# A change to a kernel

A Trainium2 kernel in raw Bass. Each change is traced through the code before it is run; then its result is given, and at the end why.

## The inputs

From the reference program:

~~~python
D_MODEL = 1024
BATCH = 1
SEQ = 256
DEPTH = 1
HEAD_DIM = 64
N_BRANCH = 4
BRANCH_WIDTH = D_MODEL // 2
SWA_HEADS = BRANCH_WIDTH // HEAD_DIM
SWA_KV_HEADS = SWA_HEADS // 4
SWA_WINDOW = 128
SWA_BLOCK = 128
CONV_CH = BRANCH_WIDTH
CONV_WIDTH = 31
FOX_HEADS = BRANCH_WIDTH // HEAD_DIM
FOX_QBLOCK = 128
FOX_FGATE_BIAS = 3.0
MOBA_HEADS = BRANCH_WIDTH // HEAD_DIM
MOBA_BLOCK = 256
MOBA_TOPK = 3
MOBA_QCHUNK = 128
D_FF = 2816
FFN_CONV_WIDTH = 3
REL_BUCKETS = 32
REL_MAX_DIST = 128
N_BIAS_HEADS = SWA_HEADS + MOBA_HEADS
EPS = 1e-6
NEG = -1e30
IN_SIZES = (
    SWA_HEADS * HEAD_DIM, SWA_KV_HEADS * HEAD_DIM, SWA_KV_HEADS * HEAD_DIM,
    2 * CONV_CH,
    FOX_HEADS * HEAD_DIM, FOX_HEADS * HEAD_DIM, FOX_HEADS * HEAD_DIM, FOX_HEADS,
    MOBA_HEADS * HEAD_DIM, MOBA_HEADS * HEAD_DIM, MOBA_HEADS * HEAD_DIM,
    N_BRANCH * D_MODEL,
)
D_IN = sum(IN_SIZES)
IN_SPLITS = tuple(int(s) for s in np.cumsum(IN_SIZES)[:-1])
CHUNK = 64
Q_BLOCK = 128
X_HEADS = 4
def setup_inputs(seed=0):
    out = dict(first_inputs(seed))
    for name, value in second_inputs(seed + 1).items():
        if name != "x":
            out[name + "_2"] = value
    return out
def setup_inputs(seed=0):
    import zlib
    import numpy as np
    out = dict(_drawn_inputs(seed))
    spreads = {}
    factors = {'sinks': 3.907,
     'lambda_k2_2': 3.256,
     'xattn_norm_g_2': 5.12,
     'mem_norm_g_2': 5.295,
     'b_gu_2': 47.185,
     'b_down_2': 54.216,
     'final_norm_g_2': 7.928,
     'ffn_norm_g_2': 6.332,
     'b_router_2': 8.0}
    for name, (base, spread) in spreads.items():
        noise = np.random.default_rng([zlib.crc32(name.encode()), seed]).standard_normal(out[name].shape)
        drawn = base * np.exp(spread * noise) if base else spread * noise
        out[name] = __import__('jax').numpy.asarray(drawn.astype(out[name].dtype))
    for name, factor in factors.items():
        out[name] = (out[name] * factor).astype(out[name].dtype)
    return out
~~~

## The kernel

This version passes the check below. Parts that the changes do not touch are left out, as marked.

~~~python
import math
from contextlib import ExitStack
import concourse.bass as bass
import numpy as np
from concourse import mybir
F32 = mybir.dt.float32
F32R = mybir.dt.float32r
I32 = mybir.dt.int32
ALU = mybir.AluOpType
ACT = mybir.ActivationFunctionType
AX = mybir.AxisListType
P = 128
S = 256
TT = S // P
D = 1024
KT = D // P
BR = D // 2
BT = BR // P
HD = 64
SWA_H, KV_H = 8, 2
SWA_WINDOW = 128
FOX_H = MOBA_H = 8
CONV_W = 31
D_FF = 2816
FT = D_FF // P
BUCKETS, MAX_DIST = 32, 128
BIAS_H = SWA_H + MOBA_H
EPS1, EPS2 = 1e-6, 1e-5
NEG = -1e30
DIFF_H, DIFF_V = 4, 128
CHUNK = 64
ROT, THETA = 16, 500000.0
LAM_INIT = 0.8 - 0.6 * math.exp(-0.3 * 0)
X_H, X_HD = 4, 256
POOL_W = (2, 4, 8, 16)
NE, TOPK = 32, 4
ALPHA, LIMIT = 1.702, 7.0
CAP = 64
OVER = S * TOPK // (CAP + 1)
TOEP = 384
SIZES = dict(qa=512, ka=128, va=128, ub=1024, qc=512, kc=512, vc=512, fc=8, qd=512, kd=512, vd=512, gz=4 * D)
# ... lines 42 to 45 left out
SLOT = 2048
RING = 4
HIGHS = 2
AREAS = 29480
SMALL = 1848
def shape_constants():
# ... lines 52 to 59 left out
    for head in range(P // HD):
# ... lines 61 to 70 left out
    parts["iota2"] = np.tile(np.arange(CAP), (P, 2))
# ... lines 72 to 98 left out
    def __init__(self, handle):
        self.handle, self.count = handle, 0
def tokens(after):
    if isinstance(after, tuple) and after and isinstance(after[0], Signal):
        return [after]
    return [t for a in after for t in tokens(a)]
class Queue:
    def __init__(self, done):
        self.done, self.items, self.seen = done, [], {}
    def waits(self, after):
        need = {}
        for s, v in tokens(after):
            if self.seen.get(s, 0) < v:
                need[s] = max(need.get(s, 0), v)
        self.seen.update(need)
        return [(s.handle, v) for s, v in need.items()]
    def __call__(self, emit, after=()):
        self.done.count += 1
        self.items.append((self.waits(after), emit, self.done.handle, 1))
        return (self.done, self.done.count)
    def matmuls(self, products, after=()):
        for n, (out, lhs, rhs, start, stop, own) in enumerate(products):
            def emit(e, out=out, lhs=lhs, rhs=rhs, start=start, stop=stop):
                return e.matmul(out, lhs, rhs, start=start, stop=stop, skip_group_check=True)
            waits = self.waits([after if n == 0 else (), own])
            last = n == len(products) - 1
            self.items.append((waits, emit, self.done.handle if last else None, 1))
        self.done.count += 1
        return (self.done, self.done.count)
    def transposes(self, pairs, ident, after=()):
        for n, (out, src) in enumerate(pairs):
            def emit(e, out=out, src=src):
                return e.transpose(out, src, ident)
            last = n == len(pairs) - 1
            self.items.append((self.waits(after if n == 0 else ()), emit, self.done.handle if last else None, 1))
        self.done.count += 1
        return (self.done, self.done.count)
    def load(self, signal, transfers, after=()):
        for n, (dst, src) in enumerate(transfers):
            def emit(e, dst=dst, src=src):
                return e.dma_start(dst, src(e) if callable(src) else src)
            self.items.append((self.waits(after if n == 0 else ()), emit, signal.handle, 16))
            signal.count += 16
        return (signal, signal.count)
class Split:
    def __init__(self, hi, lo):
        self.hi, self.lo = hi, lo
    def __getitem__(self, where):
        return Split(self.hi[where], self.lo[where])
def thrice(out, lhs, rhs, start, stop, after):
    return [(out, lhs.hi, rhs.hi, start, False, after), (out, lhs.hi, rhs.lo, False, False, ()),
            (out, lhs.lo, rhs.hi, False, stop, ())]
class Buffer:
    def __init__(self, ap, signal=None):
        self.ap, self.landed, self.free, self.held = ap, signal, [], False
class Pool:
    def __init__(self, buffers):
        self.idle = list(buffers)
    def take(self):
        b = self.idle.pop(0)
        assert not b.held
        b.held = True
        return b
    def release(self, b, readers):
        b.free, b.held = [readers], False
        self.idle.append(b)
def interleave(*stages):
    live = [iter(s) for s in stages]
    while live:
        for s in list(live):
            try:
                next(s)
            except StopIteration:
                live.remove(s)
def hybrid_moe_program(nc, a, out, const_cols):
    ctx = ExitStack()
    with ctx:
        def sem(name):
            return Signal(ctx.enter_context(nc.semaphore(name)))
        byte_at, f32r_areas = {}, {}
        def sb(name, n, parts=P, dt=F32):
            at = -(-nc.sbuf_base // 32) * 32
            t = ctx.enter_context(nc.sbuf_tensor(name, [parts, n], dt))
            byte_at[t.name], f32r_areas[t.name] = at, []
            return t
        def rounded(ap):
            t, n = ap.tensor, ap.shape[1]
            at = ap.offset % t.shape[1]
            over = nc.alloc_sbuf_tensor_at(f"{t.name}_f32r_{len(f32r_areas[t.name])}", [P, n], F32R,
                                           offset=byte_at[t.name] + 4 * at)
            f32r_areas[t.name].insert(0, (at, n, over))
            return ap
        def f32r(ap):
            part, at = divmod(ap.offset, ap.tensor.shape[1])
            first, n, over = next(r for r in f32r_areas[ap.tensor.name] if r[0] <= at < r[0] + r[1])
            return bass.AP(over, part * n + at - first, [[n, ap.ap[0][1]], *ap.ap[1:]])
        n_const = sum(w for _, w in const_cols.values())
        const_sb = sb("const_sb", n_const)
        cols_sb = sb("cols_sb", 4 * P)
# ... lines 198 to 202 left out
        arena = sb("arena", arena_n)
        flag_sb = ctx.enter_context(nc.sbuf_tensor("flag_sb", [P, 32], I32))
        pos_i = ctx.enter_context(nc.sbuf_tensor("pos_i", [P, S], I32))
        bank_t = [ctx.enter_context(nc.psum_tensor(f"bank{i}", [P, 512], F32)) for i in range(8)]
        banks = Pool([Buffer(t) for t in bank_t])
        diag_dram = nc.dram_tensor("diag_dram", (BIAS_H, TOEP), F32).ap()
        def C(name, p0=0, p1=P):
            at, w = const_cols[name]
            return const_sb[p0:p1, at:at + w]
        ident, ones = C("ident"), C("ones")
        pe, act, dve, pool = (Queue(sem(n)) for n in ("pe_done", "act_done", "dve_done", "pool_done"))
        sp = Queue(sem("sp_unused"))
        def fence():
            return [(q.done, q.done.count) for q in (pe, act, dve, pool) if q.done.count]
        def tt(o, x, y, op, after=()):
            return dve(lambda e: e.tensor_tensor(o, x, y, op), after)
        def ts(o, x, s1, op1, s2=None, op2=None, after=()):
            if op2 is None:
                return dve(lambda e: e.tensor_scalar(o, x, s1, None, op1), after)
            return dve(lambda e: e.tensor_scalar(o, x, s1, s2, op1, op2), after)
        def stt(o, x, s, y, op1, op2, after=()):
            return dve(lambda e: e.scalar_tensor_tensor(out=o, in0=x, scalar=s, in1=y, op0=op1, op1=op2), after)
        def af(o, x, f, after=(), **k):
            return act(lambda e: e.activation(o, x, f, **k), after)
        def recip(o, x, after=()):
            return dve(lambda e: e.reciprocal(o, x), after)
        def neg_max(o, x, after=()):
            return dve(lambda e: e.tensor_reduce(o, x, AX.X, ALU.max, negate=True), after)
        def evac(o, x, after, on):
            if on is act:
                return af(o, x, ACT.Copy, after)
            return dve(lambda e: e.tensor_copy(o, x), after)
        free_at = [0]
        def area(n, *dims):
            at = free_at[0]
            free_at[0] += n
            assert free_at[0] <= AREAS, free_at[0]
            return arena[:, at:at + n]
        def tiles(ap, n):
            return ap.rearrange("p (n s) -> p n s", n=n)
        def slot(i):
            return arena[:, AREAS + i * SLOT:AREAS + (i + 1) * SLOT]
        slots = [0]
        def grow(ap, free):
            b = Buffer(rounded(ap), sem(f"slot{slots[0]}_loaded"))
            b.free = free
            slots[0] += 1
            return b
# ... lines 251 to 254 left out
        ahead, depth = {}, [1]
        def split_ahead(q, made, steps):
            place, got = ahead[q][-depth[0]], []
            for n, (emit, after) in enumerate(steps):
                made.count += 1
                q.items.insert(place + n, ([(s.handle, v) for s, v in tokens(after)], emit, made.handle, 1))
                got.append((made, made.count))
            ahead[q] = [ahead[q][1] + len(steps), len(q.items)]
            return got
        def unit(transfers, split=True):
            b = ring.take()
            b.token = sp.load(b.landed, [(v(b.ap), src) for v, src in transfers], after=b.free)
            if split:
                b.high = highs.take()
                parts = [(f32r(b.high.ap[:, c:c + SLOT // 2]), f32r(b.ap[:, c:c + SLOT // 2]), b.ap[:, c:c + SLOT // 2])
                         for c in (0, SLOT // 2)]
                r = split_ahead(act, hi_made, [(lambda e, hi=hi, full=full: e.activation(hi, full, ACT.Copy),
                                                [b.token, b.high.free]) for hi, _, full in parts])
                b.halves = split_ahead(dve, lo_made, [
                    (lambda e, hi=hi, lo=lo, full=full: e.tensor_tensor(lo, full, hi, ALU.subtract), [b.token, rh])
                    for rh, (hi, lo, full) in zip(r, parts)])
            return b
        def weights_of(u, view):
            return Split(view(f32r(u.high.ap)), view(f32r(u.ap)))
        def release_unit(u, readers):
            highs.release(u.high, readers)
            ring.release(u, readers)
        def split_tile(hi, x, after):
            hi, lo = f32r(hi), f32r(x)
            r = af(hi, x, ACT.Copy, after)
            return tt(lo, x, hi, ALU.subtract, [after, r])
        def both(hi, lo):
            return Split(f32r(hi), f32r(lo))
        def columns(w, c0, n=256):
            return unit([(lambda s: s[:, 0:KT * n].rearrange("p (k n) -> p k n", k=KT),
                          w[:, c0:c0 + n].rearrange("(k p) n -> p k n", p=P))])
        def small_load(name, dst, src, queue=act, after=()):
            return queue.load(sem(name), [(dst, src)], after)
        x = tiles(x_sb[:, :], KT)
        h = tiles(rounded(h_sb[:, :]), KT)
        xin = area(2 * D).rearrange("p (t d) -> p t d", t=TT)
        first_cols = 4 * P
        first_loaded = small_load("first_loaded", const_sb[:, 0:first_cols], a["consts"][:, 0:first_cols], queue=sp)
        x_loaded = small_load("x_loaded", xin, a["x"][0].rearrange("(t p) d -> p t d", p=P), queue=sp)
        rest_loaded = small_load("rest_loaded", const_sb[:, first_cols:], a["consts"][:, first_cols:], queue=sp)
        const_loaded = [first_loaded, rest_loaded]
        rows_in = [
            [("ln1_g", a["ln1_g"][0], 8), ("b_gate", a["b_gate"][0], 32), ("conv_b", a["conv_b"][0], 4),
             ("conv_ln_g", a["conv_ln_g"][0], 4), ("conv_ln_b", a["conv_ln_b"][0], 4), ("ln2_g", a["ln2_g"][0], 8),
             ("ffn_b", a["ffn_conv_b"][0], 44), ("final_g", a["final_g"], 8)],
            [("tap0", a["ffn_conv_w"][0, 0], 44), ("tap1", a["ffn_conv_w"][0, 1], 44),
             ("attn_g", a["attn_norm_g_2"][0], 8), ("xattn_g", a["xattn_norm_g_2"][0], 8),
             ("mem_g", a["mem_norm_g_2"][0], 8), ("ffn_g", a["ffn_norm_g_2"][0], 8)],
            [("tap2", a["ffn_conv_w"][0, 2], 44), ("pool_scale", a["pool_scale_2"][0], 4),
             ("subln", a["subln_g_2"][0], 1)],
            [("conv_w", a["conv_w"][0], CONV_W * BT)],
        ]
        rows_sb = area(4 * P)
        col_at, rows_loaded = {}, []
        for t, group in enumerate(rows_in):
            r = 0
            s = sem(f"rows{t}_loaded")
            for name, src, n in group:
                flat = src if len(src.shape) == 1 else src.rearrange("a b -> (a b)")
                token = act.load(s, [(rows_sb[r:r + n, t * P:(t + 1) * P], flat.rearrange("(r p) -> r p", p=P))])
                col_at[name] = t * P + r
                r += n
            rows_loaded.append((token, r))
        def col(name, i=0):
            return cols_sb[:, col_at[name] + i:col_at[name] + i + 1]
        sm_at = [0]
        def small(n, p1=P):
            at = sm_at[0]
            sm_at[0] += -(-n // 8) * 8
            assert sm_at[0] <= SMALL
            return small_sb[0:p1, at:at + n]
        relb = small(BIAS_H, BUCKETS + 1)
        relb_ones = dve(lambda e: e.memset(relb, 1.0))
        relb_loaded = small_load("relb_loaded", relb[0:BUCKETS, :], a["rel_bias"], after=relb_ones)
        bfg = small(1, FOX_H)
        bfg_loaded = small_load("bfg_loaded", bfg, a["b_fgate"][0].rearrange("(h o) -> h o", o=1))
        sinks = small(SWA_H)
        sinks_loaded = small_load("sinks_loaded", sinks, a["sinks"][0:1, :].broadcast_to([P, SWA_H]))
        wfc = rounded(small(KT * FOX_H)).rearrange("p (k n) -> p k n", k=KT)
        w_in = a["w_in"][0]
        wfc_loaded = small_load("wfc_loaded", wfc,
                                w_in[:, OFF["fc"]:OFF["fc"] + FOX_H].rearrange("(k p) n -> p k n", p=P))
        lams = small(4 * HD)
        lam_sem = sem("lam_loaded")
        for i, n in enumerate(("lambda_q1_2", "lambda_k1_2", "lambda_q2_2", "lambda_k2_2")):
            lam_loaded = act.load(lam_sem, [(lams[:, i * HD:(i + 1) * HD], a[n][0:1, :].broadcast_to([P, HD]))])
        wrt = small(KT * NE).rearrange("p (k n) -> p k n", k=KT)
        wrt_loaded = small_load("wrt_loaded", wrt, a["w_router_2"][0].rearrange("(k p) n -> p k n", p=P))
        brt = small(NE)
        brt_loaded = small_load("brt_loaded", brt, a["b_router_2"][0:1, :].broadcast_to([P, NE]))
        pos_loaded = small_load("pos_loaded", pos_i[:, :], a["positions_2"][0:1, :].broadcast_to([P, S]))
        def turn(dst, src, ready):
            got = []
            for k in range(0, KT, 2):
                b = banks.take()
                done = pe.transposes([(b.ap[:, j * S + t * P:j * S + (t + 1) * P], src[:, t, (k + j) * P:(k + j + 1) * P])
                                      for j in range(2) for t in range(TT)], ident, after=[ready, first_loaded, b.free])
                got.append(evac(dst[:, k:k + 2, :], b.ap[:, :].rearrange("p (n s) -> p n s", n=2), done,
                                act if k % 4 else dve))
                banks.release(b, got[-1])
            return [got[k // 2] for k in range(KT)]
        eps_col = {}
        def inverse_root(mean, eps, done, dst):
            r = af(dst, mean, ACT.Sqrt, [done, eps_ready], bias=eps_col[eps])
            return recip(dst, dst, r)
        def sqrt_table():
            return af(spare[0:1, 0:1], ones[0:1, 0:1], ACT.Sqrt, first_loaded)
        rstd_free = [()]
        class Norm:
            def __init__(self, src, gain, eps, dst, dst_free=(), hi=None):
                self.src, self.gain, self.eps, self.dst, self.dst_free, self.hi = src, gain, eps, dst, dst_free, hi
                self.bank, self.squared, self.summed = banks.take(), [], 0
            def squares(self, k, n, ready, on=None):
                o, i = self.dst[:, k:k + n, :], self.src[:, k:k + n, :]
                if on is act or (on is None and (k // n) % 2):
                    r = af(o, i, ACT.Square, [ready, self.dst_free], scale=D ** -0.5)
                else:
                    r = stt(o, i, 1.0 / D, i, ALU.mult, ALU.mult, [ready, self.dst_free])
                self.squared += [r] * n
            def sums(self):
                new = range(self.summed, len(self.squared))
                self.done = pe.matmuls([(self.bank.ap[:, 0:S], ones, self.dst[:, k, :], k == 0, k == KT - 1,
                                         self.squared[k]) for k in new], after=[self.bank.free, first_loaded])
                self.summed = len(self.squared)
            def apply(self, out=None):
                rstd = rstd_sb[:, 0:S]
                root = inverse_root(self.bank.ap[:, 0:S], self.eps, [self.done, rstd_free[0]], rstd)
                banks.release(self.bank, root)
                got, lag, dst, hi = [], 2, self.dst if out is None else out, self.hi
                for k in range(KT + lag):
                    if k < KT:
                        got.append(stt(dst[:, k, :], self.src[:, k, :], col(self.gain, k), rstd, ALU.mult, ALU.mult,
                                       [root, cols_ready]))
                        rstd_free[0] = got[-1]
                    if hi is not None and k >= lag:
                        got[k - lag] = split_tile(hi[:, k - lag, :], dst[:, k - lag, :], [got[k - lag], self.dst_free])
                return got
        def rms(src, ready, gain, eps, dst, dst_free=(), hi=None):
            norm = Norm(src, gain, eps, dst, dst_free, hi)
            for k in range(0, KT, 2):
                norm.squares(k, 2, ready[k:k + 2])
            sqrt_table()
            norm.sums()
            return norm.apply()
        def project(u, act_in, ready, take, n=2):
            w = weights_of(u, lambda s: s.rearrange("p (k n) -> p k n", k=KT))
            b = banks.take()
            prods = []
            for j in range(n):
                for k in range(KT):
                    prods += thrice(b.ap[:, j * S:(j + 1) * S], w[:, k, j * P:(j + 1) * P], act_in[:, k, :],
                                    k == 0, k == KT - 1, [ready[k], u.halves[2 * k // KT]])
            done = pe.matmuls(prods, after=b.free)
            release_unit(u, done)
            banks.release(b, take(b.ap[:, 0:n * S].rearrange("p (n s) -> p n s", n=n), done))
        def project_tokens(u, act_in, ready, take, n=256):
            w = weights_of(u, lambda s: s.rearrange("p (k n) -> p k n", k=KT))
            b = banks.take()
            done = pe.matmuls([m for t in range(TT) for k in range(KT)
                               for m in thrice(b.ap[:, t * n:(t + 1) * n], act_in[:, k, t * P:(t + 1) * P],
                                               w[:, k, :], k == 0, k == KT - 1, [ready[k], u.halves[2 * k // KT]])],
                              after=b.free)
            release_unit(u, done)
            banks.release(b, take(b.ap[:, 0:TT * n].rearrange("p (t n) -> p t n", t=TT), done))
# ... lines 424 to 433 left out
        b = banks.take()
        for t, (token, r) in enumerate(rows_loaded):
            done = pe.transposes([(b.ap[:, t * P:t * P + r], rows_sb[0:r, t * P:(t + 1) * P])], ident[0:r, 0:r],
                                 after=[token, first_loaded])
        cols_ready = []
        for t, (_, r) in enumerate(rows_loaded):
# ... lines 440 to 460 left out
        fox_l, fox_rt = area(2 * S), area(2 * S)
        def fox_pair(rows, head):
            p0 = 32 * (head // 2)
            return rows[p0:p0 + 2, (head % 2) * S:(head % 2 + 1) * S]
        diag_sb = [area(TOEP)[0:n, :] for n in (SWA_H, MOBA_H)]
        b, b2 = banks.take(), banks.take()
# ... lines 467 to 477 left out
        toep_pool = Pool([Buffer(toep_a[:, i * S:(i + 1) * S], sem(f"toep{i}_loaded")) for i in range(8)])
        def toeplitz(head):
            t = toep_pool.take()
            src = bass.AP(diag_dram.tensor, head * TOEP, [[1, P], [1, S]])
            t.token = pool.load(t.landed, [(t.ap, src)], after=[stored, x_ready, t.free])
            return t
        def forget_gate():
# ... lines 485 to 505 left out
            return pool.load(s, [(fox_pair(fox_l, n)[0:1, :], zz[n:n + 1, :]) for n in range(FOX_H)] +
                             [(fox_pair(fox_rt, n)[1:2, :], ez[n:n + 1, :]) for n in range(FOX_H)],
                             after=[r, r2, one, one2])
        def keep(dst, on, scale=None, also=None):
            def take(src, done):
                if scale is not None:
                    r = af(dst, src, ACT.Copy, [done, cut_at], scale=scale) if on is act else \
                        ts(dst, src, scale, ALU.mult, after=[done, cut_at])
                else:
                    r = evac(dst, src, [done, cut_at], on)
                if also is not None:
                    also.append(r)
                return r
            return take
        made = {n: [] for n in ("qa", "ka", "va", "qc", "kc", "vc", "qd", "kd", "vd", "pad", "up", "uq", "uk", "uv")}
# ... lines 521 to 552 left out
        PARTS = (slice(0, 256), slice(256, 384))
# ... lines 554 to 572 left out
        neg_ready = ts(neg_sinks, sinks, -1.0, ALU.mult, after=sinks_loaded)
        def attend(e, ready, values, out_ap, out_free):
            b = banks.take()
            done = pe.transposes([(b.ap[:, 0:128], e.ap[:, 256:384]), (b.ap[:, 128:256], e.ap[:, 0:128]),
                                  (b.ap[:, 256:384], e.ap[:, 128:256])], ident, after=[ready, b.free])
            score_pool.release(e, done)
            p = prob_pool.take()
            got = evac(p.ap, b.ap[:, 0:384], [done, p.free, cut_at], act)
            banks.release(b, got)
            yield
            done = pe.matmuls([(out_ap, values(0), p.ap[:, 0:256], True, False, ()),
                               (out_ap[:, 128:256], values(1), p.ap[:, 256:384], False, True, ())],
                              after=[got, out_free])
            prob_pool.release(p, done)
            yield done
        def normalize(e, r, sm):
            for i, c in enumerate(PARTS):
                r = ts(e.ap[:, c], e.ap[:, c], sm[:, i:i + 1], ALU.mult, after=r)
            return r
        def head_scores(bank, q, k, extra, after):
            prods = []
            for c, qs, ks, hs in ((PARTS[0], slice(128, 256), slice(0, 256), slice(0, 256)),
                                  (PARTS[1], slice(0, 128), slice(0, 128), slice(128, 256))):
                prods.append((bank.ap[:, c], q[:, qs], k[:, ks], True, False, ()))
                for n, (l, r) in enumerate(extra(qs, ks, hs)):
                    prods.append((bank.ap[:, c], l, r, False, n == len(extra(qs, ks, hs)) - 1, ()))
            return pe.matmuls(prods, after=[bank.free, after])
# ... lines 600 to 647 left out
        PAD = CONV_W - 1
# ... lines 649 to 657 left out
                def take(src, done):
                    t = tanh_pool.take()
                    r = af(t.ap, src[:, 1, :], ACT.Tanh, [done, t.free, cut_at], scale=0.5)
                    r = stt(glu[:, c, PAD:PAD + S], t.ap, 1.0, src[:, 0, :], ALU.add, ALU.mult, [r, zero])
                    tanh_pool.release(t, r)
                    made["pad"].append(r)
                    return r
# ... lines 665 to 705 left out
        def gates():
            for i in range(16):
                def take(src, done):
                    for j in range(2):
                        r = af(gate[:, 2 * i + j, :], src[:, j, :], ACT.Tanh, [done, half_ready, cut_at],
                               bias=half_b[:, 2 * i + j:2 * i + j + 1], scale=0.5)
                        gate_ready[2 * i + j] = r
                    return r
                project(columns(w_in, OFF["gz"] + i * 256), hs, h_ready, take)
                yield
# ... lines 716 to 731 left out
        def split_branch(n):
            hi, full = yt_hi[:, BT * n:BT * (n + 1), :], yt[:, BT * n:BT * (n + 1), :]
            hi, lo = f32r(hi), f32r(full)
            r = af(hi, full, ACT.Copy, [y_ready[BT * n:BT * (n + 1)], att_end])
            r = pool(lambda e: e.tensor_tensor(lo, full, hi, ALU.subtract), r)
            y_ready[BT * n:BT * (n + 1)] = [r] * BT
# ... lines 738 to 809 left out
        def add_residual(w, src, ready, norm, scale=None):
            got = []
            for i in range(4):
                def take(ps, done):
                    xs = x[:, 2 * i:2 * i + 2, :]
                    if scale is None:
                        r = tt(xs, ps, xs, ALU.add, done)
                    else:
                        r = stt(xs, ps, scale, xs, ALU.mult, ALU.add, done)
                    got.extend([r, r])
                    return r
# ... lines 821 to 847 left out
        r = af(lamv[:, 0:2], lamv[:, 0:2], ACT.Exp, r)
        r = tt(lamv[:, 2:3], lamv[:, 0:1], lamv[:, 1:2], ALU.subtract, r)
        lam_ready = ts(lamv[:, 2:3], lamv[:, 2:3], LAM_INIT, ALU.add, after=r)
        sine, cosine, turns, posf = (arena[:, i * S:(i + 1) * S] for i in range(4))
# ... lines 852 to 862 left out
        rc = af(cosine, posf, ACT.Sin, r, scale=0.5)
        rc = tt(cosine, cosine, cosine, ALU.mult, rc)
        rot_ready = [rs, ts(cosine, cosine, -2.0, ALU.mult, 1.0, ALU.add, after=rc)]
        convolved = []
        def ff_product(i, t, tv, ready):
            q = th_pool.take()
            r = af(q.ap, tv[:, 0, :], ACT.Tanh, [ready, q.free, ff_start], scale=0.5)
            r = stt(q.ap, q.ap, 1.0, tv[:, 0, :], ALU.add, ALU.mult, r)
            r = tt(ff[:, i, :], q.ap, tv[:, 1, :], ALU.mult, r)
            th_pool.release(q, r)
            uf_pool.release(t, r)
            full, hi, lo = ff[:, i, :], ffs.hi[:, i, :], ffs.lo[:, i, :]
            r = pool(lambda e: e.tensor_copy(hi, full), [r, ff_start])
            ff_ready[i] = pool(lambda e: e.tensor_tensor(lo, full, hi, ALU.subtract), r)
        w_up = a["w_up"][0]
        depth[0] = 2
        for i in range(FT):
# ... lines 880 to 882 left out
            def take(src, done):
                t = uf_pool.take()
                tv = t.ap.rearrange("p (n s) -> p n s", n=2)
                for j in range(2):
                    f = j * FT + i
                    r0 = af(tv[:, j, :], src[:, j, :], ACT.Identity, [done, t.free, ff_start, cols_ready],
                            bias=col("ffn_b", f), scale=col("tap2", f))
                r = r0
                for lag, tap in ((1, "tap1"), (2, "tap0")):
                    for j in range(2):
                        f = j * FT + i
                        r = stt(tv[:, j, lag:S], src[:, j, 0:S - lag], col(tap, f), tv[:, j, lag:S], ALU.mult, ALU.add, r)
                convolved.append((i, t, tv, r))
                return r
            project(u, hs, h_ready, take)
            if i:
                ff_product(*convolved[i - 1])
# ... lines 900 to 924 left out
        x_ready = norm.apply(out=x)
        next(memory)
        block2 = fence()
        norm = Norm(x, "attn_g", EPS2, h, block2, h_hi)
# ... lines 929 to 931 left out
        norm.sums()
        next(memory)
        h_ready = norm.apply()
        gate0 = free_at[0] = qkv0 - 32 * S
        up, uq, uk = (tiles(area(BT * S), BT) for _ in range(3))
        uv = area(TT * BR).rearrange("p (t n) -> p t n", t=TT)
        mix, mix_hi = (tiles(rounded(area(KT * S)), KT) for _ in range(2))
        score_pool = Pool([Buffer(area(384)) for _ in range(4)])
# ... lines 940 to 943 left out
        assert free_at[0] <= AREAS - 5 * SLOT
        w_in2 = a["w_in_2"][0]
        def rotate(dst, i, ready):
            b = banks.take()
            done = pe.matmuls([(b.ap[:, 0:S], C("rot"), dst[:, i, :], True, True, ready)], after=b.free)
            r1 = tt(dst[:, i, :], dst[:, i, :], cosine, ALU.mult, [done, rot_ready])
            t = rot_tmp.take()
            r2 = tt(t.ap, b.ap[:, 0:S], sine, ALU.mult, [done, rot_ready, t.free])
            banks.release(b, r2)
            r = tt(dst[:, i, :], dst[:, i, :], t.ap, ALU.add, [r1, r2])
            rot_tmp.release(t, r)
            return r
        rot_tmp = Pool([Buffer(arena[:, (4 + i) * S:(5 + i) * S]) for i in range(2)])
        rotated = {"uq": [()] * BT, "uk": [()] * BT}
        for i in range(2):
            project(columns(w_in2, BR + i * 256), hs, h_ready,
                    keep(uq[:, 2 * i:2 * i + 2, :], act, HD ** -0.5, made["uq"]))
            project(columns(w_in2, 2 * BR + i * 256), hs, h_ready,
                    keep(uk[:, 2 * i:2 * i + 2, :], dve, None, made["uk"]))
            if i:
                next(memory)
            for j in range(2 * i, 2 * i + 2):
                rotated["uq"][j] = rotate(uq, j, made["uq"][i])
                rotated["uk"][j] = rotate(uk, j, made["uk"][i])
        def values_and_pool():
            for i in range(2):
                project_tokens(columns(w_in2, 3 * BR + i * 256), h_in, in_ready,
                               keep(uv[:, :, i * 256:(i + 1) * 256], act, None, made["uv"]))
                yield
            for i in range(2):
                project(columns(w_in2, i * 256), h_in, in_ready, keep(up[:, 2 * i:2 * i + 2, :], act, None, made["up"]))
                yield
            yield from pooling()
        h_in, in_ready = hs, h_ready
        mix_ready = [()] * KT
        def pooling():
            M = 16
            two = [arena[:, 6 * S + i * (M + S):6 * S + (i + 1) * (M + S)] for i in range(2)]
            wp = unit([(lambda s: s[:, 0:BT * P].rearrange("p (g n) -> p g n", g=BT),
                        a["w_pool_2"][0].rearrange("g p n -> p g n"))], split=False)
            wpv = wp.ap[:, 0:BT * P].rearrange("p (g n) -> p g n", g=BT)
            zero = [dve(lambda e, t=t: e.memset(t[:, 0:M], 0.0), block2) for t in two]
            b = None
            r = ()
            for g, win in enumerate(POOL_W):
                u = up[:, g, :]
                r = dve(lambda e, u=u: e.tensor_copy(two[0][:, M:M + S], u), [made["up"], zero, r])
                cur = 0
                for i in range(g + 1):
                    s, d = two[cur], two[1 - cur]
                    r = tt(d[:, M:M + S], s[:, M:M + S], s[:, M - 2 ** i:M - 2 ** i + S], ALU.add, r)
                    cur = 1 - cur
                s, d = two[cur], two[1 - cur]
                r = stt(d[:, M:M + S], s[:, M:M + S], 1.0 / win, u, ALU.mult, ALU.subtract, r)
                r = tt(d[:, M:2 * M], s[:, M:2 * M], C("invc")[:, g * M:(g + 1) * M], ALU.mult, r)
                r = tt(d[:, M:2 * M], d[:, M:2 * M], u[:, 0:M], ALU.subtract, r)
                b = banks.take()
                done = pe.matmuls([(b.ap[:, 0:S], wpv[:, g, :], d[:, M:M + S], True, True, ())],
                                  after=[r, b.free, wp.token])
                r = ts(mix[:, g, :], b.ap[:, 0:S], col("pool_scale", g), ALU.mult, after=[done, block2])
                banks.release(b, r)
                mix_ready[g] = split_tile(mix_hi[:, g, :], mix[:, g, :], [r, block2])
                yield
            ring.release(wp, done)
        def diff(heads):
            for head in heads:
                maps = []
                for m in range(2):
                    stat, bank = stats.take(), banks.take()
                    rows = slice(m * HD, (m + 1) * HD)
                    done = head_scores(bank, uq[rows, head, :], uk[rows, head, :],
                                       lambda qs, ks, hs: [(ident, C("chunk1")[:, hs])],
                                       [rotated["uq"][head], rotated["uk"][head]])
                    e, r, sm = softmax(bank, done, stat)
                    maps.append((e, r, sm, stat))
                (e0, r0, s0, st0), (e1, r1, s1, st1) = maps
                r = ts(s1, s1, lamv[:, 2:3], ALU.mult, after=[r1, lam_ready])
                for i, c in enumerate(PARTS):
                    r = ts(e1.ap[:, c], e1.ap[:, c], s1[:, i:i + 1], ALU.mult, after=r)
                    r = stt(e0.ap[:, c], e0.ap[:, c], s0[:, i:i + 1], e1.ap[:, c], ALU.mult, ALU.subtract, [r, r0])
                stats.release(st0, r)
                stats.release(st1, r)
                score_pool.release(e1, r)
                yield
                ob = banks.take()
                for step in attend(e0, [r, made["uv"]], lambda kb: uv[:, kb, head * P:(head + 1) * P],
                                   ob.ap[:, 0:S], ob.free):
                    if step is None:
                        yield
                    else:
                        done = step
                o = mix[:, BT + head, :]
                r = evac(o, ob.ap[:, 0:S], [done, block2], dve)
                banks.release(ob, r)
                t = rot_tmp.take()
                r2 = af(t.ap, o, ACT.Square, [r, t.free], scale=DIFF_V ** -0.5)
                b = banks.take()
                done = pe.matmuls([(b.ap[:, 0:S], ones, t.ap, True, True, ())], after=[r2, b.free])
                root = inverse_root(b.ap[:, 0:S], EPS2, done, t.ap)
                banks.release(b, root)
                r = stt(o, o, col("subln"), t.ap, ALU.mult, ALU.mult, root)
                r = ts(o, o, 1.0 - LAM_INIT, ALU.mult, after=r)
                mix_ready[BT + head] = split_tile(mix_hi[:, BT + head, :], o, [r, block2])
                rot_tmp.release(t, r)
                yield
        interleave(values_and_pool(), diff((0, 2)), diff((1, 3)))
        norm = Norm(x, "xattn_g", EPS2, h, fence(), h_hi)
        x_ready = add_residual(a["w_out_2"][0], both(mix_hi, mix), mix_ready, norm)
        h_ready = norm.apply()
        for _ in range(2):
            next(memory)
        cq, co = memt, mix
        cq_ready, co_ready = [], [()] * KT
        before = fence()
        cut_at = before
        for i in range(4):
            project(columns(a["w_cq_2"][0], i * 256), hs, h_ready,
                    keep(cq[:, 2 * i:2 * i + 2, :], act, X_HD ** -0.5, cq_ready))
        wide = [Buffer(arena[:, gate0 + i * 512:gate0 + (i + 1) * 512]) for i in range(4)]
        es, ps = Pool(wide[0:2]), Pool(wide[2:4])
        def cross(heads):
            for head in heads:
                stat, bank, e = stats.take(), banks.take(), es.take()
                prods = []
                for t in range(TT):
                    for d in range(2):
                        f = 2 * head + d
                        prods.append((bank.ap[:, t * S:(t + 1) * S], cq[:, f, t * P:(t + 1) * P], ck[:, f, :],
                                      d == 0, d == 1, ()))
# ... lines 1073 to 1082 left out
                stats.release(stat, r)
                yield
                b = banks.take()
                done = pe.transposes([(b.ap[:, kb * S + t * P:kb * S + (t + 1) * P],
                                       e.ap[:, t * S + kb * P:t * S + (kb + 1) * P])
                                      for kb in range(2) for t in range(TT)], ident, after=[r, b.free])
                es.release(e, done)
                p = ps.take()
                got = evac(p.ap, b.ap[:, :], [done, p.free, before], act)
                banks.release(b, got)
                yield
                ob = banks.take()
                done = pe.matmuls([(ob.ap[:, d * S:(d + 1) * S], cv[:, kb, head * X_HD + d * P:head * X_HD + (d + 1) * P],
                                    p.ap[:, kb * S:(kb + 1) * S], kb == 0, kb == 1, ())
                                   for d in range(2) for kb in range(2)], after=[got, ob.free, cv_ready])
                ps.release(p, done)
                r = evac(co[:, 2 * head:2 * head + 2, :], ob.ap[:, :].rearrange("p (n s) -> p n s", n=2), [done, before], dve)
                banks.release(ob, r)
                r = split_tile(mix_hi[:, 2 * head:2 * head + 2, :], co[:, 2 * head:2 * head + 2, :], [r, before])
                co_ready[2 * head] = co_ready[2 * head + 1] = r
                yield
        interleave(memory, cross((0, 2)), cross((1, 3)))
        for m in (memx_a, memn_a):
# ... lines 1106 to 1116 left out
        x_tok = area(TT * D).rearrange("p (t d) -> p t d", t=TT)
        def turn_back(dst, src, ready):
            got = []
            for t in range(TT):
                for q in range(2):
                    b = banks.take()
                    done = pe.transposes([(b.ap[:, j * P:(j + 1) * P], src[:, 4 * q + j, t * P:(t + 1) * P])
                                          for j in range(4)], ident, after=[ready, b.free])
                    got.append(evac(dst[:, t, q * 512:(q + 1) * 512], b.ap[:, :], [done, moe0], act))
                    banks.release(b, got[-1])
            return got
        htok_ready = turn_back(h_tok, h, h_ready)
        xtok_ready = turn_back(x_tok, x, x_ready)
        def expert_table(n=NE):
            return area(TT * n).rearrange("p (t n) -> p t n", t=TT)
# ... lines 1132 to 1134 left out
        scal = area(16)
        r = tt(logit, b.ap[:, 0:TT * NE].rearrange("p (t n) -> p t n", t=TT),
               brt.rearrange("p (o n) -> p o n", o=1).broadcast_to([P, TT, NE]), ALU.add, [done, brt_loaded, moe0])
        banks.release(b, r)
        for t in range(TT):
            r0 = dve(lambda e, t=t: e.max(top8[:, t, :], logit[:, t, :]), r)
        r = r0
        def spread(columns):
            return columns.broadcast_to([P, TT, NE])
        per_token = scal[:, 0:3 * TT].rearrange("p (n t o) -> p n t o", n=3, o=1)
        left, shift, total = (per_token[:, n, :, :] for n in range(3))
        least = spread(top8[:, :, TOPK - 1:TOPK])
        shifted = tt(shift_x, logit, spread(top8[:, :, 0:1]), ALU.subtract, r)
        ex = af(gates_x, shift_x, ACT.Exp, shifted)
        r = tt(mask, logit, least, ALU.is_gt, r)
        rt = tt(tmp, logit, least, ALU.is_equal, r)
        r = dve(lambda e: e.tensor_reduce(left, mask, AX.X, ALU.add), r)
# ... lines 1152 to 1207 left out
        def expert_weights(src_gu, src_dn):
            gu = [unit([(lambda s: s, src_gu(k))], split=False) for k in range(KT)]
            dn = [unit([(lambda s: s.rearrange("p (k n) -> p k n", k=2), src_dn(k))], split=False) for k in range(KT // 2)]
            return gu, dn
# ... lines 1212 to 1276 left out
            def scatter():
                fin = pe.matmuls([(y_acc[2 * t + c].ap[:, :], st.ap[c * CAP:(c + 1) * CAP, t * P:(t + 1) * P],
                                   y.ap[c * CAP:(c + 1) * CAP, :], False, last, ()) for t in range(TT) for c in range(2)],
                                 after=[r, st_ready])
                yb_p.release(y, fin)
                seT_p.release(st, fin)
                return fin
            return result, scatter
        def pick_expert(e):
            return pick(lambda t: pos_x[:, t, e:e + 1], lambda t: gates_x[:, t, e:e + 1], [pos_ready, gates_ready])
# ... lines 1287 to 1291 left out
            def between(e=e):
                if scatter is not None:
                    scatter()
                else:
                    pe.matmuls([(y_acc[2 * t + c].ap[:, :], gates_e[:, t * P:(t + 1) * P],
                                 bdn[:, c * 512:(c + 1) * 512], True, False, ()) for t in range(TT) for c in range(2)],
                               after=[ge_ready, bdn_loaded, [y.free for y in y_acc]])
                return pick_expert(e + 1) if e + 1 < NE else None
# ... lines 1300 to 1307 left out
        T = tbl[:, 0:64].rearrange("p (t n) -> p t n", t=TT)
# ... lines 1309 to 1343 left out
            def own(e, n=n):
                if n not in owner_of:
                    owner_of[n] = e.value_load(flag_sb[0:1, 1 + n:2 + n], min_val=0, max_val=NE - 1)
                return owner_of[n]
# ... lines 1348 to 1388 left out
        def _(e):
            run(e, sp.items)
        @block.gpsimd
        def _(e):
            run(e, pool.items)
        @block.scalar
        def _(e):
            run(e, act.items)
        @block.tensor
        def _(e):
            run(e, pe.items)
        @block.vector
        def _(e):
            run(e, dve.items)
INPUTS = ["x", "ln1_g", "w_in", "b_gate", "b_fgate", "sinks", "conv_w", "conv_b", "conv_ln_g", "conv_ln_b", "w_br",
# ... lines 1404 to 1408 left out
def kernel(**inputs):
# ... lines 1410 to 1416 left out
    a = {name[3:]: nc.dram_tensor(name, v.shape, mybir.dt.from_np(v.dtype), kind="ExternalInput").ap()
         for name, v in arrays.items()}
    out = nc.dram_tensor("out", (1, S, D), F32, kind="ExternalOutput").ap()
# ... lines 1420 to 1423 left out
~~~

## The check

Each version is built for the chip and then run in the instruction-level simulator with its race detector on. The run must end, and the outputs must be finite and agree with the reference within bounds. A version can fail by a data race, a semaphore race, a deadlock, NaN or inf, wrong values, a read of memory that it has not written, or a refusal by the build. The simulator fills memory that was never written with NaN and refuses most reads of bytes that still belong to an earlier tile. The race detector takes semaphore waits and drains, with what follows from them, as order. Queue order serves between TensorE's matmuls and transposes, except in the row-tile case below; on another engine it does not order a compute instruction's write after an earlier compute instruction's read, whatever the distance. It also counts as data races, when nothing orders them, two engines on one PSUM bank and 32-partition quadrant, reads included; two matmuls from different row tiles of one tiling mode into one bank and quadrant; and two Pool instructions in which different Q7 cores both read or both write the same 16 partitions, the cores being counted from each operand's start partition. A wait on an engine's compute instruction covers its earlier compute instructions. Most reads of SBUF or PSUM bytes last written under another tensor's name are refused, padding included.

## Change 1, to the kernel above

~~~diff
--- before.py
+++ after.py
@@ -288,7 +288,7 @@
         def columns(w, c0, n=256):
             return unit([(lambda s: s[:, 0:KT * n].rearrange("p (k n) -> p k n", k=KT),
                           w[:, c0:c0 + n].rearrange("(k p) n -> p k n", p=P))])
-        def small_load(name, dst, src, queue=act, after=()):
+        def small_load(name, dst, src, queue=pool, after=()):
             return queue.load(sem(name), [(dst, src)], after)
         x = tiles(x_sb[:, :], KT)
         h = tiles(rounded(h_sb[:, :]), KT)
@@ -316,7 +316,7 @@
             s = sem(f"rows{t}_loaded")
             for name, src, n in group:
                 flat = src if len(src.shape) == 1 else src.rearrange("a b -> (a b)")
-                token = act.load(s, [(rows_sb[r:r + n, t * P:(t + 1) * P], flat.rearrange("(r p) -> r p", p=P))])
+                token = pool.load(s, [(rows_sb[r:r + n, t * P:(t + 1) * P], flat.rearrange("(r p) -> r p", p=P))])
                 col_at[name] = t * P + r
                 r += n
             rows_loaded.append((token, r))
@@ -342,7 +342,7 @@
         lams = small(4 * HD)
         lam_sem = sem("lam_loaded")
         for i, n in enumerate(("lambda_q1_2", "lambda_k1_2", "lambda_q2_2", "lambda_k2_2")):
-            lam_loaded = act.load(lam_sem, [(lams[:, i * HD:(i + 1) * HD], a[n][0:1, :].broadcast_to([P, HD]))])
+            lam_loaded = pool.load(lam_sem, [(lams[:, i * HD:(i + 1) * HD], a[n][0:1, :].broadcast_to([P, HD]))])
         wrt = small(KT * NE).rearrange("p (k n) -> p k n", k=KT)
         wrt_loaded = small_load("wrt_loaded", wrt, a["w_router_2"][0].rearrange("(k p) n -> p k n", p=P))
         brt = small(NE)
@@ -967,13 +967,15 @@
                 rotated["uk"][j] = rotate(uk, j, made["uk"][i])
         def values_and_pool():
             for i in range(2):
+                project(columns(w_in2, i * 256), h_in, in_ready, keep(up[:, 2 * i:2 * i + 2, :], act, None, made["up"]))
+                yield
+            pools = pooling()
+            for i in range(2):
                 project_tokens(columns(w_in2, 3 * BR + i * 256), h_in, in_ready,
                                keep(uv[:, :, i * 256:(i + 1) * 256], act, None, made["uv"]))
+                next(pools)
                 yield
-            for i in range(2):
-                project(columns(w_in2, i * 256), h_in, in_ready, keep(up[:, 2 * i:2 * i + 2, :], act, None, made["up"]))
-                yield
-            yield from pooling()
+            yield from pools
         h_in, in_ready = hs, h_ready
         mix_ready = [()] * KT
         def pooling():
@@ -983,15 +985,16 @@
                         a["w_pool_2"][0].rearrange("g p n -> p g n"))], split=False)
             wpv = wp.ap[:, 0:BT * P].rearrange("p (g n) -> p g n", g=BT)
             zero = [dve(lambda e, t=t: e.memset(t[:, 0:M], 0.0), block2) for t in two]
-            b = None
+            def gp(o, x, y, op, after):
+                return pool(lambda e: e.tensor_tensor(o, x, y, op), after)
             r = ()
             for g, win in enumerate(POOL_W):
                 u = up[:, g, :]
-                r = dve(lambda e, u=u: e.tensor_copy(two[0][:, M:M + S], u), [made["up"], zero, r])
+                r = pool(lambda e, u=u: e.tensor_copy(two[0][:, M:M + S], u), [made["up"], zero, r])
                 cur = 0
                 for i in range(g + 1):
                     s, d = two[cur], two[1 - cur]
-                    r = tt(d[:, M:M + S], s[:, M:M + S], s[:, M - 2 ** i:M - 2 ** i + S], ALU.add, r)
+                    r = gp(d[:, M:M + S], s[:, M:M + S], s[:, M - 2 ** i:M - 2 ** i + S], ALU.add, r)
                     cur = 1 - cur
                 s, d = two[cur], two[1 - cur]
                 r = stt(d[:, M:M + S], s[:, M:M + S], 1.0 / win, u, ALU.mult, ALU.subtract, r)
~~~

### Trace

**Step 1. The hunks, in order.**
- Hunk 1: the default queue of `small_load` goes from `act` to `pool`, each load keeping its own semaphore.
- Hunk 2: the row loads into `rows_sb`, semaphores `rows0_loaded` to `rows3_loaded`, move to `pool`.
- Hunk 3: the four lambda loads on `lam_loaded` move to `pool`.
- Hunk 4: `values_and_pool` emits the two `up` projections first. Then come two trips, each of one `uv` projection and one `next(pools)`, then the rest of `pooling`.
- Hunk 5: in `pooling`, the copy into `two[0]` and the doubling adds move from `dve` to `pool`, the adds through `gp`; `b = None` goes.

**Step 2. Loads on another queue.** Could a count be met by the wrong increments? `rows0_loaded` takes eight loads, 8 × 16 = 128, and the consumer waits on the last token, 128. `lam_loaded` reaches 4 × 16 = 64, and `lam_loaded` holds the last token. Only the full total is awaited, and the Trainium skill's DMA page says a SWDGE transfer always posts all 16 increments, so the totals hold.

`relb_loaded` still has `after=relb_ones`, now evaluated by the Pool queue's own `waits`. The dtypes are unchanged by the diff; the visible sources and destinations are plain copies. Users of `small_load` in left-out parts are not seen. The visible form makes waits only on tokens already issued, so queue order makes no cycle here.

**Step 3. Ring slots with `wp` taken earlier.** Call the idle list [a, b, c, d, e, f] on entry. up0 takes a, up1 takes b, uv0 takes c, `wp` takes d and keeps it, uv1 takes e. The idle list is then [f, a, b, c, e], and d joins at the end of `pooling`. The residual units take f, a, b, c, so none of their loads waits for the last pooling matmul through the ring. No take meets an empty list. `split=False` takes no `highs` buffer.

Could `split_ahead` place a split before what it waits for? The uv1 split waits for the load into e, freed by a unit before up0, and for the high half freed by up1. Both matmul groups are emitted before the place recorded at uv0. With depth 1 that is the place used, and up1's inputs precede it. No cycle appears.

**Step 4. The Pool operations in `pooling`.** At g = 0, `pool` copies `u` to `two[0][:, 16:272]` after `made["up"]` (both entries present, since both projections come first), `zero` and `r`. The add then writes `two[1]` from `two[0]` after `r`. Pool tokens live on `pool_done`, so `waits` emits a wait on Pool's own semaphore, which the GPSIMD page asks for only across cores; here every operand starts at partition 0.

The `stt` on `dve` waits for the add and writes `two[0]`, whose reader was that add. It also reads `u`, written by Activation; the Pool copy waited for it, so the order follows. The matmul waits for the last `tt`.

At g = 1 the copy waits for `r`, the `ts` after the matmul, which covers PE's read of `two[0]` and the earlier Vector reads. g = 3 does four adds with shifts 1, 2, 4, 8, all within the 16 zeroed columns. Both operands are SBUF fp32, legal for Pool. `b` is assigned by `b = banks.take()` before use. These hold.

**Step 5. Who reads `uv`, and behind which wait?** The reader is `attend`, called with `ready=[r, made["uv"]]`. That list is used in its first step: `done = pe.transposes(..., ident, after=[ready, b.free])`. The value matmul comes after a `yield` and waits only for `after=[got, out_free]`. So the order of the `uv` writes rests on `made["uv"]` being filled when the transposes are emitted. Does the new order keep that?

`interleave(values_and_pool(), diff((0, 2)), diff((1, 3)))` gives each live stage one step per round. Before the change:
- Round 1: uv0, then the scores of heads 0 and 1.
- Round 2: uv1, then the transposes of heads 0 and 1, with two entries in `made["uv"]`.

After the change:
- Round 1: up0; scores of heads 0 and 1.
- Round 2: up1; transposes of heads 0 and 1. `made["uv"]` is still `[]`, so `tokens` yields nothing for it. `got`, the Activation copy of the probabilities, is issued here.
- Round 3: uv0 is projected and its Activation `keep` copy to `uv[:, :, 0:256]` is issued; `next(pools)` runs g = 0; then heads 0 and 1 issue their value matmuls.

**Step 6. Does another wait close it?** Head 0 reads `uv[:, kb, 0:128]` and head 1 reads `uv[:, kb, 128:256]`, both written by the uv0 copy of round 3. `got` has an Activation count from round 2, lower than that of the uv0 copy, so waiting for it does not cover the copy. `out_free` is `ob.free`, of a bank taken in round 2.

PE has run the uv0 matmuls just before, but that orders PE against PE and not against Activation's later copy out of PSUM. The g = 0 pooling matmul in between waits for Vector work that descends from Pool and from the `up` copies, also of earlier counts, and for `wp.token`. Its `b.free` belongs to another bank: uv0's bank was just returned to the tail of the idle list. The Vector work of g = 0 that the pooling matmul waits for carries no token of the uv0 copy either.

So nothing printed orders the Activation write of `uv[:, :, 0:256]` before head 0's PE reads. The pooling chain may delay PE long enough for the values to have landed, but that is timing, not a semaphore.

**Step 7. Heads 2 and 3.** Their transposes come in later rounds, after uv1 of round 4, and by then `made["uv"]` holds both entries. Only heads 0 and 1 lose the wait.

**Step 8. Weighing.** The load moves, the ring order and the Pool adds stand on the lines quoted. The lost wait of step 6 is in the instruction stream on every schedule: `made["uv"]` is empty when heads 0 and 1 take their tokens. Stale or unwritten values would follow only if PE actually arrives first, so the unordered pair is the likelier first report. The forecast is a data race on `uv` between Activation's copy and the value matmuls of head 0.

Verdict before the run: it fails with a data race (chance of passing: 4 in 100).

### Result

The version failed with a data race.

~~~text
RaceCondition: Single-core race (core 0)
READ(arena) without proper synchronization with prior op WRITE(arena) which is Activation instruction #478, but this READ is only synchronized with Activation instructions through #477.
Prior Instruction I-3660 : ACT Activation wait:S[pe_done]>=209 out=[dt.float32@arena_set+9728:[[43816, 128], [512, 2], [1, 256]]] in=[dt.float32@bank7_set:[[512, 128], [1, 512]], 0, 1, 0] func=ActivationFunctionType.Copy  update:S[act_done]++1
Current Instruction I-9601 :  PE Matmult wait:S[act_done]>=292 out=[dt.float32@bank1_set:[[512, 128], [1, 256]]] in=[dt.float32@arena_set+16384:[[43816, 128], [1, 256]], dt.float32@arena_set+9728:[[43816, 128], [1, 128]]] start_tensor_calc=True stop_tensor_calc=False tile_size=(128, 128) tile_position=(0, 0) 
~~~

## Trying a fix

Steps 5 and 6 found this fault. The unsynchronized write, Activation #478, is the uv0 copy at `arena` +9728; the current PE matmul reads there while ordered only through #477. Its value product needs `made["uv"]` evaluated when the product is emitted.

~~~diff
--- before.py
+++ after.py
@@ -1031,5 +1031,5 @@
                 ob = banks.take()
                 for step in attend(e0, [r, made["uv"]], lambda kb: uv[:, kb, head * P:(head + 1) * P],
-                                   ob.ap[:, 0:S], ob.free):
+                                   ob.ap[:, 0:S], [ob.free, made["uv"]]):
                     if step is None:
                         yield
~~~

`attend` flattens `out_free` only after its `yield`; the list then holds the uv0 token, which covers columns 0 to 255 for heads 0 and 1. Heads 2 and 3 find both tokens. The copy is emitted earlier and depends on earlier PE work, so no cycle is expected. No space is added. The remaining risk is a second fault in the moved loads or Pool adds, or in left-out lines, which the first report hid. Chance of passing: 90 in 100.

The patched version passed the check.

The run confirms that the wait closes the reported race and that the moved loads and Pool adds pass together; no run tested one hunk alone, and the patched version was not run on a chip. It cures the fault: heads 0 and 1 take the token of the copy that writes their columns. Nothing of the change is given up, but their value products now wait for that copy. `made["uv"]` in the `ready` list of `attend` is left over: empty for heads 0 and 1, and for heads 2 and 3 earlier than the read needs.

## Why change 1 failed

The rule is that a read on one engine of another engine's write must be ordered after that write by semaphore waits or drains, directly or through a chain of them. It comes from the race report and from the Trainium skill's architecture page, which calls unsynchronised access a real hazard. Before the change the transposes carried that wait, and the value matmuls followed them on PE. On a chip the matmuls could therefore read stale or unwritten values (not run).

The trace in hindsight. Step 5 decided it, with step 6 ruling out `got`, `out_free`, PE order and the pooling matmul as substitutes. The counts 8 × 16 = 128 and 4 × 16 = 64 recount correctly. Step 7 holds: heads 2 and 3 reach their transposes in round 5, after the second `uv` copy of round 4.

The patched version passed with the queue moves, the Pool adds and the new projection order kept, so the run bears out what steps 2, 3 and 4 closed. Step 3 takes `depth` as 1 and the ring as six buffers at this point, which lines that are left out set, and step 2 leaves the unseen `small_load` users open; the pass reports no fault from either.

To carry over. When generator stages that are interleaved get reordered, check for each wait list filled by one stage whether the entries for the data that is read exist at the moment another stage's instruction takes its tokens, or whether another wait gives the order, since a missing entry adds no wait and raises no error when the instruction is emitted.
